# A change to a kernel

A Trainium2 kernel in raw Bass. Each change is traced through the code before it is run; then its result is given, and at the end why.

## The inputs

From the reference program:

~~~python
D_MODEL = 1024
BATCH = 1
SEQ = 256
DEPTH = 2
CHUNK = 64
DN_HEADS = 8
DN_DK = 128
DN_DV = 128
DN_WIDTH = DN_HEADS * DN_DK
CONV_K = 4
SA_HEADS = 8
SA_HD = 128
SA_WIDTH = SA_HEADS * SA_HD
IDX_HEADS = 8
IDX_HD = 64
TOPK_MAX = 256
Q_BLOCK = 128
XA_HEADS = 4
XA_HD = 256
XA_WIDTH = XA_HEADS * XA_HD
N_MEM = 256
ROPE_THETA = 500000.0
ROPE_DIV = 4
D_FF = ((8 * D_MODEL // 3 + 255) // 256) * 256
N_BRANCH = 3
NORM_EPS = 1e-6
IN_SIZES = (DN_WIDTH, DN_WIDTH, DN_HEADS * DN_DV, DN_HEADS * DN_DV, DN_HEADS, DN_HEADS,
            SA_WIDTH, SA_WIDTH, SA_WIDTH, IDX_HEADS * IDX_HD, IDX_HD, IDX_HEADS,
            XA_WIDTH, N_BRANCH * D_MODEL)
N_IN = sum(IN_SIZES)
GRID_W = 64
CTX_LEN = 256
N_EVEN = (DEPTH + 1) // 2
N_ODD = DEPTH // 2
N_MOD = 6
EPS = 1e-6
ROPE_BASE = 10000.0
POOL_WINDOWS = (2, 4, 8, 16)
POOL_GROUP = D_MODEL // 16
POOL_WIDTH = POOL_GROUP * len(POOL_WINDOWS)
DIFF_HEAD_DIM = 64
DIFF_V_DIM = 2 * DIFF_HEAD_DIM
MLA_HEADS = D_MODEL // 128
def setup_inputs(seed=0):
    out = dict(first_inputs(seed))
    for name, value in second_inputs(seed + 1).items():
        if name != "x":
            out[name + "_2"] = value
    return out
def setup_inputs(seed=0):
    import zlib
    import numpy as np
    out = dict(_drawn_inputs(seed))
    spreads = {}
    factors = {'norm_mem': 5.749,
     'dn_norm': 3.416,
     'mod_b_2': 2.856,
     'pool_scale_2': 2.674,
     'q_norm_g_2': 5.73,
     'kv_norm_g_2': 4.273}
    for name, (base, spread) in spreads.items():
        noise = np.random.default_rng([zlib.crc32(name.encode()), seed]).standard_normal(out[name].shape)
        drawn = base * np.exp(spread * noise) if base else spread * noise
        out[name] = __import__('jax').numpy.asarray(drawn.astype(out[name].dtype))
    for name, factor in factors.items():
        out[name] = (out[name] * factor).astype(out[name].dtype)
    return out
~~~

## The kernel

This version passes the check below. Parts that the changes do not touch are left out, as marked.

~~~python
import math
from contextlib import ExitStack
import numpy as np
import concourse.bass as bass
from concourse import mybir
F32 = mybir.dt.float32
I32 = mybir.dt.int32
F32R = mybir.dt.float32r
ACT = mybir.ActivationFunctionType
ALU = mybir.AluOpType
AXX = mybir.AxisListType.X
P = 128
# ... lines 13 to 20 left out
SAH = 8
# ... lines 22 to 26 left out
DH = 6
# ... lines 28 to 31 left out
RING = 6
# ... lines 33 to 52 left out
assert all(n >= min(T, 2 * T // (r + 1)) for r, n in enumerate(ROWS))
TILES = tuple((r, j, ROWS_AT[r] + P * j, min(P, ROWS[r] - P * j)) for r in range(NE) for j in range((ROWS[r] + P - 1) // P))
TILE_AT = tuple(next(n for n, x in enumerate(TILES) if x[0] == r) for r in range(NE))
# ... lines 56 to 58 left out
def rotation(pairs):
    r = np.zeros((P, P), np.float32)
    for out_row, in_row, sign in pairs:
        r[in_row, out_row] = sign
    return r
def make_consts():
# ... lines 65 to 67 left out
    c["ident"] = np.eye(P, dtype=np.float32)
# ... lines 69 to 114 left out
    at, off = {}, 0
    for name, a in parts.items():
        at[name] = (off, a.shape[1])
        off += a.shape[1]
    return np.ascontiguousarray(np.concatenate(list(parts.values()), axis=1)), at
def make_consts_2():
# ... lines 121 to 123 left out
    row, col = (t // 64).astype(np.float32), (t % 64).astype(np.float32)
    inv = (np.float32(10000.0) ** (-np.arange(16, dtype=np.float32) / 16)).astype(np.float32)
    ang = np.zeros((P, T), np.float32)
    for r in range(P):
        ang[r] = (row if r % 64 < 32 else col) * inv[r % 16]
# ... lines 129 to 148 left out
        self.banks = [ctx.enter_context(nc.psum_tensor(f"bank{b}", [P, 512], F32)) for b in range(BANKS)]
# ... lines 150 to 160 left out
    def at(self, stage, tag):
        return self.sem(stage), self.value(stage, tag)
# ... lines 163 to 171 left out
class Engine:
    def __init__(self, counts, eng, name):
        self.c, self.eng, self.name = counts, eng, name
        self.latest = None
    def count(self, stage=None, tag=None, by=1):
        stage = stage or f"{self.name}_step"
        n = self.c.advance(stage, by)
        if tag is not None:
# ... lines 180 to 189 left out
class Tensor(Engine):
    def __init__(self, counts, eng):
        super().__init__(counts, eng, "tensor")
        self.fills, self.turn, self.bank = [1] * BANKS, 0, None
        self.in_turn = BANKS
    def take(self, tag, bank=None):
        if bank is None:
            bank, self.turn = self.turn, (self.turn + 1) % self.in_turn
        held = self.fills[bank]
        self.fills[bank] += 1
        self.c.found[("bank", tag)] = (bank, self.fills[bank])
        self.bank = self.c.banks[bank]
        return self.c.sem(f"bank_read{bank}"), held
    def filled(self, tag):
        return self.count(f"bank_full{self.c.found[('bank', tag)][0]}", tag)
class Stream:
# ... lines 206 to 208 left out
    def add(self, name, source, n, width=SLAB, first=0, split=False):
        self.phases[name] = (source, self.total, n, width, first)
# ... lines 211 to 218 left out
    source, g0, _, _, _ = stream.phases["moe"]
    sync.wait_ge(*c.at("experts_ranked", "all"))
    for r in range(NE):
        at = sync.value_load(slab_of[0:1, r:r + 1], min_val=0, max_val=EXPERT_SLABS * (NE - 1))
# ... lines 223 to 229 left out
def load_stream(sync, stream, ring, c):
    for name, (source, g0, n, width, first) in stream.phases.items():
        if name == "moe":
            continue
        def load(i, slot, before):
            if before is not None:
                sync.wait_ge(c.sem(f"slab_done{slot}"), before)
            index = bass.ds(i, 1)
            sync.dma_start(ring[:, slot, 0:width], source[index].rearrange("a p n -> p (a n)"))\
# ... lines 239 to 252 left out
def gemm_tensor(te, stream, name, ring, tag, rhs, cols, tiles=KT):
    _, g0, n, _, _ = stream.phases[name]
# ... lines 255 to 280 left out
    _, g0, _, _, _ = stream.phases[name]
# ... lines 282 to 294 left out
    _, g0, n, _, _ = stream.phases[name]
# ... lines 296 to 311 left out
    ps = te.bank
    for i in range(tiles):
        last = te.c.nc.tensor.matmul(ps[:, 0:cols], k["ones"], squares[:, i, 0:cols],
                                     start=i == 0, stop=i == tiles - 1)
    last.then_inc(*te.filled(tag))
def norm_scalar(sc, tag, src, squares, root, tiles, cols):
    nc = sc.c.nc
    if sc.last_norm is not None:
# ... lines 320 to 323 left out
    ps = sc.c.bank(tag)
    nc.scalar.activation(root[:, 0:cols], ps[:, 0:cols], ACT.Sqrt, bias=sc.eps[:, 0:1], scale=1.0 / (tiles * P)).then_inc(*sc.emptied(tag))
    sc.last_norm = tag
def norm_vector(ve, tag, src, gain, root, out, tiles, cols, streams=None):
# ... lines 328 to 331 left out
    parts = [(slice(0, cols), gain, None)] if streams is None else streams
    for at, g, _ in parts:
# ... lines 334 to 336 left out
    if streams is not None:
        ins.then_inc(*ve.count())
        ve.eng.wait_ge(*ve.last())
        for at, _, shift in parts:
# ... lines 341 to 343 left out
def raw_high(sc, tag, src, gain, high, i, after):
    sc.eng.wait_ge(*after)
    sc.c.nc.scalar.activation(high[:, i, :], src[:, i, :], ACT.Copy, scale=gain[:, i:i + 1]).then_inc(*sc.count("raw_high", (tag, i)))
# ... lines 347 to 361 left out
        last = ve.c.nc.vector.tensor_tensor(low[:, i, :], hn[:, i, :], high[:, i, :], ALU.subtract)
# ... lines 363 to 366 left out
    ps = te.bank
    for i in range(tiles):
        last = te.c.nc.tensor.matmul(ps[:, 0:cols], k["ones"], squares[:, i, 0:cols], start=i == 0, stop=i == tiles - 1)
# ... lines 370 to 377 left out
def mean_scalar(sc, tag, root, tiles):
    sc.eng.wait_ge(*sc.c.full(tag))
    sc.c.nc.scalar.activation(root, sc.c.bank(tag)[:, 0:T], ACT.Sqrt, bias=sc.eps[:, 0:1], scale=1.0 / (tiles * P))\
# ... lines 381 to 385 left out
def square_pairs(sc, tag, src, squares, ready=None):
# ... lines 387 to 389 left out
        last = sc.c.nc.scalar.activation(squares[:, 2 * j:2 * j + 2, :], src[:, 2 * j:2 * j + 2, :], ACT.Square)
# ... lines 391 to 395 left out
def shifted_tiles(sc, tag, normed, shift, out, first=0, end=KT):
# ... lines 397 to 404 left out
def token_sums(te, k, tag, squares, heads, tiles, bank=None):
    te.eng.wait_ge(*te.take(("sums", tag), bank))
    ps = te.bank
    for p in range(tiles):
        for h in range(heads):
            n = 2 * (heads * p + h)
            last = te.c.nc.tensor.matmul(ps[:, n:n + 2], squares[:, h, p * P:(p + 1) * P], k["ones"][:, 0:2], start=True, stop=True)
    last.then_inc(*te.filled(("sums", tag)))
def token_spread(te, k, tag, values, heads, tiles, per_bank, js=None, bank=None):
    te.eng.wait_ge(*te.c.at("inverse", tag))
    for j in js or range(heads // per_bank):
        te.eng.wait_ge(*te.take(("spread", tag, j), bank))
        ps = te.bank
        for i in range(per_bank):
            for p in range(tiles):
                n = 2 * (heads * p + per_bank * j + i)
                last = te.c.nc.tensor.matmul(ps[:, (tiles * i + p) * P:(tiles * i + p + 1) * P], values[:, n:n + 1].to_broadcast([P, P]),
                                             k["ident"], start=True, stop=True)
        last.then_inc(*te.filled(("spread", tag, j)))
def token_root(sc, tag, values, n, scale):
    sc.eng.wait_ge(*sc.c.full(("sums", tag)))
    sc.c.nc.scalar.activation(values[:, 0:n], sc.c.bank(("sums", tag))[:, 0:n], ACT.Sqrt, bias=sc.eps[:, 0:1], scale=scale)\
        .then_inc(*sc.emptied(("sums", tag)))
# ... lines 428 to 446 stand in the diff
        tiles = x["turn"]
        te.eng.wait_ge(*te.take((tag, "turned", u)))
        ps = te.bank
        for j, (sub, kt) in enumerate(tiles):
            last = nc.tensor.transpose(ps[:, j * P:(j + 1) * P], P_of(u)[:, sub, kt * P:(kt + 1) * P], ident)
        last.then_inc(*te.filled((tag, "turned", u)))
    def out(u):
        x = units[u]
        te.eng.wait_ge(*te.c.empty((tag, "turned", u)))
        te.eng.wait_ge(*te.take((tag, "mixed", u)))
        ps = te.bank
        for col, pairs in x["out"](PT_of(u)):
            for j, (lhsT, rhs) in enumerate(pairs):
# ... lines 460 to 467 stand in the diff
            turned(u - 2)
        if 0 <= u - 3 < n:
            out(u - 3)
ATT_BUF = 3
def att_vector(ve, tag, units, P_of, mx, sm, scale, combine=None, kept=None, beside=None, after=0):
    nc = ve.c.nc
    n = len(units)
    def front(u):
        x = units[u]
        s, nk, subs = P_of(u), x["nk"], x["subs"]
        if x["mask"] is None:
            at = 0
            for b, bank in enumerate(x["logits"]):
                ve.eng.wait_ge(*ve.c.full((tag, "logits", u, b)))
                src = ve.c.bank((tag, "logits", u, b))[:, 0:512].rearrange("p (s k) -> p s k", s=len(bank))[:, :, 0:nk]
                ins = nc.vector.tensor_reduce(mx[:, u % ATT_BUF, at:at + len(bank)], src, AXX, ALU.max)
                at += len(bank)
            ins.then_inc(*ve.count())
            ve.eng.wait_ge(*ve.last())
            nc.vector.tensor_scalar(mx[:, u % ATT_BUF, 0:subs], mx[:, u % ATT_BUF, 0:subs], -scale, None,
# ... lines 488 to 491 left out
        at = 0
        for b, bank in enumerate(x["logits"]):
            ve.eng.wait_ge(*ve.c.full((tag, "logits", u, b)))
            ps = ve.c.bank((tag, "logits", u, b))
            m = len(bank)
            src = ps[:, 0:512].rearrange("p (s k) -> p s k", s=m)[:, :, 0:nk]
            ins = nc.vector.scalar_tensor_tensor(out=s[:, at:at + m, 0:nk], in0=src, scalar=scale,
                                                 in1=x["mask"].unsqueeze(1).to_broadcast([P, m, nk]),
                                                 op0=ALU.mult, op1=ALU.add)
            ins.then_inc(*ve.emptied((tag, "logits", u, b)))
            at += m
        ve.eng.wait_ge(*ve.last())
        nc.vector.tensor_reduce(mx[:, u % ATT_BUF, 0:subs], s[:, 0:subs, 0:nk], AXX, ALU.max).then_inc(*ve.count())
        ve.eng.wait_ge(*ve.last())
        nc.vector.tensor_scalar(mx[:, u % ATT_BUF, 0:subs], mx[:, u % ATT_BUF, 0:subs], -1.0, None,
                                        ALU.mult).then_inc(*ve.count("maxed", (tag, u)))
    def back(u):
        x = units[u]
        s, nk, subs = P_of(u), x["nk"], x["subs"]
        if x["mask"] is None:
            for b in range(len(x["logits"])):
                ve.eng.wait_ge(*ve.c.empty((tag, "logits", u, b)))
        else:
            ve.eng.wait_ge(*ve.c.at("exped", (tag, u)))
        if combine is not None:
            first, second = kept[:, u:u + 1], sm[:, u % ATT_BUF, 1:2]
            nc.vector.reciprocal(second, second).then_inc(*ve.count())
            ve.eng.wait_ge(*ve.last())
            nc.vector.scalar_tensor_tensor(out=second, in0=second, scalar=first, in1=combine, op0=ALU.mult, op1=ALU.mult).then_inc(*ve.count())
            ve.eng.wait_ge(*ve.last())
            nc.vector.scalar_tensor_tensor(out=s[:, 0, 0:nk], in0=s[:, 1, 0:nk], scalar=second, in1=s[:, 0, 0:nk],
                                           op0=ALU.mult, op1=ALU.add).then_inc(*ve.count("probs", (tag, u)))
            return
        r = sm[:, u % ATT_BUF, 0:subs]
        nc.vector.reciprocal(r, r).then_inc(*ve.count())
        ve.eng.wait_ge(*ve.last())
        for j in range(subs):
            ins = nc.vector.tensor_scalar(s[:, j, 0:nk], s[:, j, 0:nk], r[:, j:j + 1], None, ALU.mult)
        ins.then_inc(*ve.count("probs", (tag, u)))
    for u in range(n + 1 + after):
        if u < n:
            front(u)
        if 1 <= u <= n:
# ... lines 535 to 541 stand in the diff
        x = units[u]
        sc.eng.wait_ge(*sc.c.at("maxed", (tag, u)))
        if x["mask"] is None:
            if u >= ATT_BUF:
                sc.eng.wait_ge(*sc.c.full((tag, "turned", u - ATT_BUF)))
            at = 0
            for b, bank in enumerate(x["logits"]):
                ps = sc.c.bank((tag, "logits", u, b))[:, 0:512].rearrange("p (s k) -> p s k", s=len(bank))
                for i in range(len(bank)):
                    total = sm[:, u % ATT_BUF, at:at + 1] if kept is None or at else kept[:, u:u + 1]
                    ins = nc.scalar.activation(P_of(u)[:, at, 0:x["nk"]], ps[:, i, 0:x["nk"]], ACT.Exp, scale=scale,
                                               bias=mx[:, u % ATT_BUF, at:at + 1], accum_out=total)
                    at += 1
                ins.then_inc(*sc.emptied((tag, "logits", u, b)))
            return
        for j in range(x["subs"]):
            ins = nc.scalar.activation(P_of(u)[:, j, 0:x["nk"]], P_of(u)[:, j, 0:x["nk"]], ACT.Exp,
                                       bias=mx[:, u % ATT_BUF, j:j + 1], accum_out=sm[:, u % ATT_BUF, j:j + 1])
        ins.then_inc(*sc.count("exped", (tag, u)))
    def turned(u):
        x = units[u]
        sc.eng.wait_ge(*sc.c.full((tag, "turned", u)))
        ps = sc.c.bank((tag, "turned", u))
        if u >= ATT_BUF:
            sc.eng.wait_ge(*sc.c.full((tag, "mixed", u - ATT_BUF)))
        w = len(x["turn"]) * P
        nc.scalar.activation(PT_of(u)[:, 0:w], ps[:, 0:w], ACT.Copy).then_inc(*sc.emptied((tag, "turned", u)))
    def out(u):
        sc.eng.wait_ge(*sc.c.full((tag, "mixed", u)))
        ps = sc.c.bank((tag, "mixed", u))
# ... lines 572 to 579 stand in the diff
        if 0 <= u - 2 < n:
            turned(u - 2)
        if 0 <= u - 3 < n:
            out(u - 3)
def rounded_tensor(te, stream, name, rounded):
    _, g0, _, _, _ = stream.phases[name]
    s0 = stream.split[name]
    nc, c = te.c.nc, te.c
    high, low = rounded
    def products(q, turn, pairs, ready=None, summed=None, used=True):
        slot, g = (s0 + q) % 3, g0 + q
        te.eng.wait_ge(c.sem(f"slab_done{g % RING}"), turn + (g // RING + 1))
        for out, kk, xh, xl, start, stop in pairs:
            if ready:
                te.eng.wait_ge(*ready(kk))
            wh, wl = high[:, slot, kk * P:(kk + 1) * P], low[:, slot, kk * P:(kk + 1) * P]
            nc.tensor.matmul(out, wh, xh, start=start, stop=False, skip_group_check=True)
            nc.tensor.matmul(out, wl, xh, start=False, stop=False, skip_group_check=True)
# ... lines 598 to 603 left out
def round_high(sc, stream, name, ring, high, own=False):
    _, g0, _, width, _ = stream.phases[name]
    s0 = stream.split[name]
    nc, c = sc.c.nc, sc.c
    def step(q, turn):
# ... lines 609 to 612 left out
        nc.scalar.activation(high[:, s % 3, 0:width], ring[:, g % RING, 0:width], ACT.Copy).then_inc(c.sem("high_ready"), 1)
    return step
def round_low(eng, stream, name, ring, rounded, subtract):
    _, g0, _, width, _ = stream.phases[name]
# ... lines 617 to 619 left out
    def step(q, turn):
        g, s = g0 + q, s0 + q
        eng.eng.wait_ge(c.sem("high_ready"), turn * RING + (s + 1))
        subtract(low[:, s % 3, 0:width], ring[:, g % RING, 0:width], high[:, s % 3, 0:width], ALU.subtract)\
# ... lines 624 to 631 left out
def split_gemm_tensor(te, stream, name, tag, rounded, x, cols=T, part=None, ready=None, tiles=KT):
    _, g0, n, _, _ = stream.phases[name]
# ... lines 634 to 639 left out
    turns = loops(end) if first == 0 and ready is None else 0
# ... lines 641 to 656 left out
    _, g0, n, _, _ = stream.phases[name]
# ... lines 658 to 688 left out
def ffn_tensor(te, stream, name, tag, rounded, x, hidden, steps, raw=None, ready=None, normed=None, between=None, hook=None):
# ... lines 690 to 694 left out
    def gate_up(q, turn, bank, x=x):
# ... lines 696 to 742 left out
def ffn_scalar(sc, stream, name, tag, ring, high, silu, steps, raw=None, hook=None):
# ... lines 744 to 789 left out
    sc.latest = ("silu_ready", s0 + steps)
# ... lines 791 to 859 left out
def tiles_of(r):
    return [(n, j, at, rows) for n, (rank, j, at, rows) in enumerate(TILES) if rank == r]
# ... lines 862 to 871 left out
def experts_tensor(te, stream, rounded, picked, acted, hid, rows_out, spots, ident):
    _, g0, _, _, _ = stream.phases["moe"]
# ... lines 874 to 895 left out
    def turned(r, n, turn):
        te.eng.wait_ge(c.sem("moe_hidden"), turn * 2 + (MOE_CHUNKS * r + n + 1))
        for _, j, at, rows in tiles_of(r):
            ps = c.banks[4 + 2 * ((r + n) % 2) + j]
            for f in range(2):
                last = nc.tensor.transpose(ps[:, f * P:f * P + rows], acted[0:rows, (r + n) % 2, j, f * P:(f + 1) * P], ident[0:rows, 0:rows])
# ... lines 902 to 917 left out
    def scatter(r):
        te.eng.wait_ge(c.sem("moe_rows"), r + 1)
        pairs = [(part, n, j, rows) for n, j, at, rows in tiles_of(r) for part in range(2)]
        for i in range(KT):
            out = c.banks[i // 2][:, T * (i % 2):T * (i % 2 + 1)]
            for m, (part, n, j, rows) in enumerate(pairs):
                last = mm(out, rows_out[part][0:rows, j, i * P:(i + 1) * P], spots[0:rows, n, :], start=m == 0, stop=m == len(pairs) - 1)
# ... lines 925 to 938 left out
def experts_scalar(sc, stream, ring, high, acted, hid, rows_out, row_w):
    _, g0, _, _, _ = stream.phases["moe"]
# ... lines 941 to 950 left out
        for _, j, at, rows in tiles_of(r):
# ... lines 952 to 956 left out
        for _, j, at, rows in tiles_of(r):
# ... lines 958 to 960 left out
    def rows_high(r):
# ... lines 962 to 964 left out
        for n, j, at, rows in tiles_of(r):
            for half in range(2):
                last = nc.scalar.activation(rows_out[0][0:rows, j, 512 * half:512 * (half + 1)], c.banks[2 * j + half][0:rows, :],
                                            ACT.Copy, scale=row_w[0:rows, n:n + 1])
# ... lines 969 to 989 left out
    _, g0, _, _, _ = stream.phases["moe"]
# ... lines 991 to 1000 left out
        for _, j, at, rows in tiles_of(r):
# ... lines 1002 to 1006 left out
        for _, j, at, rows in tiles_of(r):
# ... lines 1008 to 1013 left out
        for n, j, at, rows in tiles_of(r):
# ... lines 1015 to 1052 left out
        last = nc.vector.memset(c.banks[b][:, 0:2], 0.0).then_inc(*ve.emptied(("moe", b)))
def tile_of(a, i):
    return a[:, bass.ds(i, 1), :].rearrange("p a t -> p (a t)")
def program(nc, dram, known):
    ctx = ExitStack()
    c = Counts(nc, ctx, known)
    with ctx:
# ... lines 1060 to 1081 left out
        arena = sb("arena", [P, 33 * T + 28 * T + 8 * 2048 + 1536])
        A = arena[:, 0:33 * T].rearrange("p (k t) -> p k t", t=T)
        Bq = arena[:, 33 * T:61 * T].rearrange("p (k t) -> p k t", t=T)
        W = arena[:, 61 * T:]
# ... lines 1086 to 1098 left out
        sm = lambda o, n: small[:, 256 + o:256 + o + n]
        beta, gneg, y0, y1, y2, gate = sm(0, 16), sm(16, 8), sm(24, 16), sm(40, 16), sm(56, 16), sm(72, 16)
        graw, gexp, bexp, iw = sm(88, 64), sm(152, 64), sm(216, 16), sm(232, 16)
        mx = sm(248, 6).rearrange("p (a b) -> p a b", b=2)
        smx = sm(254, 6).rearrange("p (a b) -> p a b", b=2)
        m8 = sm(264, 8)
        nrm = sm(272, 48)
        C = W[:, 0:24 * T].rearrange("p (k t) -> p k t", t=T)
# ... lines 1107 to 1132 left out
        even_w = (rounded("even_w_high", 23808, 3, SLAB), rounded("even_w_low", 26880, 3, SLAB))
        even_x = (rounded("even_x_high", 8192, KT, 2 * T), rounded("even_x_low", 4096, KT, 2 * T))
        merged_x = (rounded("merged_high", w_at + 14848, KT, T), rounded("merged_low", w_at + 12800, KT, T))
        branches = (A[:, 24:32, :], Bq[:, 16:24, :], C[:, 0:8, :])
        branch_tmp = W[:, 12288:12800].rearrange("p (a t) -> p a t", a=2)
        gates_w = (rounded("gates_w_high", w_at + 2048, 3, SLAB), rounded("gates_w_low", w_at + 5120, 3, SLAB))
        hidden = (rounded("hidden_high", 18432, 2, T), rounded("hidden_low", 18944, 2, T))
        ffn_x = [(rounded(f"ffn_x_high{s}", at, KT, T), rounded(f"ffn_x_low{s}", at + 2048, KT, T))
                 for s, at in enumerate((19456, 24576))]
        silu = arena[:, 23552:24064].rearrange("p (a t) -> p a t", a=2)
        exact = arena[:, 24064:24576].rearrange("p (a t) -> p a t", a=2)
        mtmp = W[:, 0:512].rearrange("p (a t) -> p a t", a=2)
        P_of = lambda u: att_p[:, u % 3]
        PT_of = lambda u: att_t[:, u % 3]
        T2 = 2 * T
        def room(at, tiles, cols):
            return arena[:, at:at + tiles * cols].rearrange("p (k t) -> p k t", t=cols)
        H, hn2, sq2 = room(0, KT, T2), room(4096, KT, T2), room(8192, KT, T2)
# ... lines 1151 to 1161 stand in the diff
        Zo, cqn, ckvn = room(12288, 7, T2), room(15872, 4, T), room(16896, 2, T2)
        QN, KV = room(17920, 12, T), room(20992, 16, T2)
        att_p3 = arena[:, 4096:7168].rearrange("p (r s k) -> p r s k", r=3, s=2)
        att_t3 = arena[:, 15872:17408].rearrange("p (r k) -> p r k", r=3)
        cq_x = (rounded("cq_high", 29184, 4, T), rounded("cq_low", 15872, 4, T))
        ckv_x = (rounded("ckv_high", 30208, 2, T2), rounded("ckv_low", 16896, 2, T2))
        out_w = (rounded("odd_out_w_high", 12288, 3, SLAB), rounded("odd_out_w_low", 29184, 3, SLAB))
        vtok3 = arena[:, 8192:12288].rearrange("p (a n) -> p a n", a=4)
        def placed(name, at, *shape):
            return nc.alloc_sbuf_tensor_at(name, [P, *shape], F32R, offset=at)
        late_x = (placed("late_x_high", squares_at, KT, T), placed("late_x_low", hn_at, KT, T))
        latent_x = (placed("latent_high", hn_at, KT, T), rounded("latent_low", 17920, KT, T))
        n_rows = ROWS_AT[NE]
        xtok = (placed("xtok_high", x_at, 2, D), placed("xtok_low", squares_at, 2, D))
        rows_out = (placed("rows_high", x_at, 2, D), placed("rows_low", squares_at, 2, D))
        hid = (placed("hid_high", hn_at, 2, 2, 2, P), placed("hid_low", hn_at + 4096, 2, 2, 2, P))
        picked = (rounded("picked_high", 4096, KT, n_rows), rounded("picked_low", 4096 + KT * n_rows, KT, n_rows))
        moe_at = 4096 + 2 * KT * n_rows
# ... lines 1180 to 1183 left out
        acted = arena[:, act_at:act_at + 1024].rearrange("p (a j n) -> p a j n", a=2, j=2)
        scr = arena[:, act_at:act_at + 1024]
# ... lines 1186 to 1190 left out
        kept = arena[:, act_at + 1024:act_at + 1024 + 256]
        five, ranked = kept[:, 0:40].rearrange("p (v e) -> p v e", v=5), kept[:, 40:80].rearrange("p (v r) -> p v r", v=5)
        chosen, key, rank_of = kept[:, 80:96], kept[:, 96:104], kept[:, 104:112]
        row_w = kept[:, 112:112 + len(TILES)]
        slab_of = kept[:, 128:136].bitcast(I32)
# ... lines 1196 to 1203 left out
        first_sums, head_eps = small[:, 240:264], small[:, 264:288]
        mx2 = small[:, 504:510].rearrange("p (a b) -> p a b", b=2)
        smx2 = small[:, 510:516].rearrange("p (a b) -> p a b", b=2)
        mod = lambda l, n, s: mods[:, l, 8 * n:8 * n + 8, s]
        both = lambda a, s: slice(0, T) if s == 0 else slice(T, T2)
        def diff_units():
            units = []
            for s in range(2):
                k0, nk = (0, T2) if s == 0 else (T, T)
                for p in range(NP2):
                    for h in range(DH):
                        q = slice(s * T + p * P, s * T + (p + 1) * P)
                        units.append(dict(
                            logits=[[(0, nk, [(Z[64 * j:64 * j + 64, 2 + h, q], Z[64 * j:64 * j + 64, 8 + h, k0:k0 + nk])])]
                                    for j in range(2)],
                            nk=nk, subs=2, mask=None, turn=[(0, kt) for kt in range(nk // P)],
                            out=lambda pt, h=h, nk=nk, k0=k0: [
                                (0, [(vtok2[:, k0 // P + kt, h * P:(h + 1) * P], pt[:, kt * P:(kt + 1) * P])
                                     for kt in range(nk // P)])],
                            dst=(Z[:, 2 + h, q], P)))
            return units
        def latent_units():
            units = []
            for p in range(NP2):
                for h in range(MH):
                    q, r = slice(p * P, (p + 1) * P), slice(64 * (h % 2), 64 * (h % 2) + 64)
                    units.append(dict(
                        logits=[[(0, T2, [(QN[:, h, q], KV[:, h, :]), (QN[r, 8 + h // 2, q], Zo[r, 6, :])])]],
                        nk=T2, subs=1, mask=None, turn=[(0, kt) for kt in range(4)],
# ... lines 1233 to 1235 left out
            return units
# ... lines 1237 to 1254 left out
        stream.add("uq", dram["w_uq"], 12, width=512, split=True)
        stream.add("ukv", dram["w_ukv"], 16, width=256, split=True)
# ... lines 1257 to 1260 left out
        def sa_units(l):
            units = []
            for p in range(NP2):
                for h in range(0, SAH, 2):
                    nk = P * (p + 1)
                    units.append(dict(
                        logits=[[((i * 256), nk, [(Bq[:, h + i, p * P:(p + 1) * P], Bq[:, SAH + h + i, 0:nk])])
# ... lines 1268 to 1274 left out
            return units
        def xa_units(l):
            units = []
            for p in range(NP2):
                for h in range(0, XAH, 2):
                    units.append(dict(
                        logits=[[(i * 256, T, [(C[:, 2 * (h + i) + d, p * P:(p + 1) * P], C[:, 8 + 2 * (h + i) + d, :])
# ... lines 1282 to 1288 left out
            return units
# ... lines 1290 to 1298 left out
        def _(pool):
# ... lines 1300 to 1308 left out
            for dst, name in ((H[:, :, T:T2], "ctx"), (rope[:, :, :].rearrange("p a t -> p (a t)"), "tables2"),
# ... lines 1310 to 1317 left out
        def _(pe):
            te = Tensor(c, pe)
            ident, mm = k["ident"], nc.tensor.matmul
# ... lines 1321 to 1323 left out
            def turn_mods(n):
                pe.wait_ge(*c.at("mods_row", n))
                for i in range(MOD_COLS // P):
                    at = 2 * (n * (MOD_COLS // P) + i)
                    if n % MOD_GROUPS < MODS_ALONE:
                        last = nc.tensor.transpose(mod_bank[:, at:at + 2], mrow[0:2, n % 2, i * P:(i + 1) * P], ident[0:2, 0:2])
# ... lines 1330 to 1332 left out
            def mixed_mod(l, name, q):
# ... lines 1334 to 1341 left out
                for j in range(4):
                    for a, rounded_w in enumerate(gates_w):
# ... lines 1344 to 1359 left out
            for l in range(DEPTH):
# ... lines 1361 to 1380 left out
                for p in range(NP2):
                    last = nc.tensor.transpose(ps[:, p * P:(p + 1) * P], A[:, 32, p * P:(p + 1) * P], ident)
# ... lines 1383 to 1395 left out
                for j, m in enumerate(("upto", "after", "chunk0", "chunk1")):
# ... lines 1397 to 1401 left out
                for g in range(4):
                    p, h0 = g // 2, 4 * (g % 2)
                    for name, at in (("ktok", 8), ("vtok", 16)):
                        pe.wait_ge(*te.take((name, l, g)))
                        ps = te.bank
                        for i in range(4):
                            last = nc.tensor.transpose(ps[:, i * P:(i + 1) * P], A[:, at + h0 + i, p * P:(p + 1) * P], ident)
# ... lines 1409 to 1425 left out
                for g in range(4):
# ... lines 1427 to 1430 left out
                    for i in range(4):
                        last = nc.tensor.transpose(ps[:, i * P:(i + 1) * P], Pl[:, 4 * g + i, :], ident)
                    last.then_inc(*te.filled(("x0", l, g)))
                for lev in range(1, 6):
                    for g in range(4):
# ... lines 1436 to 1445 left out
                        if lev > 1:
                            pe.wait_ge(*te.take(("turn", l, lev, g)))
                            ps = te.bank
                            for i in range(4):
                                last = nc.tensor.transpose(ps[:, i * P:(i + 1) * P], X[:, 4 * g + i, :], ident)
# ... lines 1451 to 1473 left out
                def rope_product(j):
# ... lines 1475 to 1484 left out
                    for i, m in enumerate(mats):
# ... lines 1486 to 1532 left out
                def sparse_values(j):
# ... lines 1534 to 1537 left out
                    for i in range(4):
                        last = nc.tensor.transpose(ps[:, i * P:(i + 1) * P], Bq[:, 16 + h0 + i, kt * P:(kt + 1) * P], ident)
# ... lines 1540 to 1556 left out
                att_tensor(te, k, ("sa", l), sa_units(l), P_of, PT_of, ident)
                pe.wait_ge(*c.at("late_split", (l, 3)))
                split_gemm_tensor(te, stream, f"xq{l}", l, mem_w, late_x)
                for j in range(4):
# ... lines 1561 to 1564 left out
                    for i in range(4):
                        last = nc.tensor.transpose(ps[:, i * P:(i + 1) * P], C[:, 16 + h0 + i, kt * P:(kt + 1) * P], ident)
# ... lines 1567 to 1569 left out
                att_tensor(te, k, ("xa", l), xa_units(l), P_of, PT_of, ident)
# ... lines 1571 to 1603 left out
                products(q, 0, [(bank[:, at], kk, even_x[0][:, kk, at], even_x[1][:, kk, at], kk == 0, kk == KT - 1)
                                for kk in range(KT)], ready, used=used)
            def x_sums(tag, src, bank, ready):
                pe.wait_ge(*te.take(tag, bank=bank))
                for i in range(KT):
                    if i % 2 == 0:
                        pe.wait_ge(*ready(i // 2))
                    last = mm(te.bank[:, 0:T], k["ones"], src[:, i, :], start=i == 0, stop=i == KT - 1)
                last.then_inc(*te.filled(tag))
            pe.wait_ge(*c.at("shift_split", (("e1", 1), KT - 1)))
            for q in range(3):
                pe.wait_ge(*te.take(("even_in", 0, q), bank=(g0 + q) % RING))
                even_slab(q, slice(T, T2), used=False)
                if q == 0:
                    x_sums("e1_plain", sq8, 6, lambda b: c.at("squared", ("e1_plain", b)) if b == 3 else c.at("x_squared", b))
                    x_sums("e1_gained", hn, 7, lambda b: c.at("squared", ("e1_gained", b)))
            for q in range(3):
                even_slab(q, slice(0, T), ready=(lambda kk: c.at("shift_split", (("e1", 0), kk))) if q == 0 else None)
# ... lines 1622 to 1627 stand in the diff
                    pe.wait_ge(*te.take(("axial", j), bank=6))
                    mm(te.bank[:, :].rearrange("p (a t) -> p a t", a=2), rot_ax, Z[:, 2 + 2 * j:4 + 2 * j, 0:T], start=True, stop=True).then_inc(*te.filled(("axial", j)))
                if q in (12, 14):
                    pe.wait_ge(*c.at("pooled", "all"))
                    for j in ((q - 12) // 2,):
                        pe.wait_ge(*te.take(("pool", j), bank=7))
                        mm(te.bank[:, :], pool_w[:, j * P:(j + 1) * P], Z[:, j, :], start=True, stop=True).then_inc(*te.filled(("pool", j)))
# ... lines 1635 to 1646 stand in the diff
            head_bank = te.bank
            def head_sum(u):
# ... lines 1649 to 1655 stand in the diff
            te.in_turn = BANKS
            token_spread(te, k, "heads", nrm, DH, 4, 1)
            def even_out(s, first, end):
                name = f"even_out{s}"
                products = rounded_tensor(te, stream, name, ffn_w)
                at = slice(s * T, (s + 1) * T)
                for q in range(first, end):
                    pe.wait_ge(*te.take((name, 0, q), bank=(stream.phases[name][1] + q) % RING))
                    products(q, 0, [(te.bank[:, 0:T], kk, pooled_high[:, kk, at] if kk < 2 else heads_high[:, kk - 2, at],
                                     mixed_low[:, kk, at], kk == 0, kk == KT - 1) for kk in range(KT)],
                             (lambda kk: c.at("mixed_split", max(kk, 1))) if s == q == 0 else None)
            even_out(0, 0, KT)
            even_out(1, 0, 1)
            folded_mean(te, k, ("e2", 0), root_mix, 6)
            even_out(1, 1, KT)
            for n, (side, sums) in enumerate(((("e2", 1), root_mem), (("o1", 0), root_mix))):
                pe.wait_ge(*c.at("shift_split", (("e2", n), KT - 1)))
                def hook(f):
# ... lines 1674 to 1688 left out
            split_gemm_tensor(te, stream, "ukv", 0, ffn_w, ckv_x, T2, ready=lambda kk: c.at("latent_split", ("ckv", 1)), tiles=2)
# ... lines 1690 to 1698 left out
            for kt in range(4):
                for j in range(2):
                    pe.wait_ge(*te.take(("ovt", kt, j)))
                    ps = te.bank
                    for i in range(4):
                        last = nc.tensor.transpose(ps[:, i * P:(i + 1) * P], KV[:, 8 + 4 * j + i, kt * P:(kt + 1) * P], ident)
# ... lines 1705 to 1707 left out
            att_tensor(te, k, "latent", latent_units(), lambda u: att_p3[:, u % 3], lambda u: att_t3[:, u % 3], ident)
# ... lines 1709 to 1725 left out
            for p in range(NP2):
                for j in range(2):
                    pe.wait_ge(*te.take(("xtok", p, j)))
                    ps = te.bank
                    for i in range(4):
                        last = nc.tensor.transpose(ps[:, i * P:(i + 1) * P], hn[:, 4 * j + i, p * P:(p + 1) * P], ident)
# ... lines 1732 to 1741 left out
            for n, (c0, c1) in enumerate(GATHERS):
# ... lines 1743 to 1756 left out
            for n, (r, j, at, rows) in enumerate(TILES):
# ... lines 1758 to 1760 left out
            for j in range(4):
                pe.wait_ge(*te.take(("spread", j)))
                ps = te.bank
                for i in range(2):
                    for p in range(NP2):
                        w = ranked[:, p, 2 * j + i:2 * j + i + 1].to_broadcast([P, P])
                        last = mm(ps[:, (2 * i + p) * P:(2 * i + p + 1) * P], w, ident, start=True, stop=True)
                last.then_inc(*te.filled(("spread", j)))
            experts_tensor(te, stream, moe_w, picked, acted, hid, rows_out, spots, ident)
            norm_tensor(te, k, "last", sq2, KT, T)
        @block.scalar
        def _(act):
# ... lines 1773 to 1792 left out
            for l in range(DEPTH):
# ... lines 1794 to 1806 left out
                def conv_first(i):
                    act.wait_ge(*c.empty((f"dn{l}", l, i)))
                    af(conv[0][:, i, :], A[:, i, :], ACT.Copy, scale=tap(i)).then_inc(*sc.count("conv_first", (l, i)))
# ... lines 1810 to 1816 left out
                for i in range(DN):
                    if i >= RAW:
# ... lines 1819 to 1821 left out
                        if i < 24:
                            af(conv[i // 8][:, i % 8, :], ps[:, 0:T], ACT.Copy, scale=tap(i)).then_inc(*sc.count("conv_first", (l, i)))
# ... lines 1824 to 1879 left out
                for g in range(4):
# ... lines 1881 to 1887 left out
                    af(DEC, DEC, ACT.Exp, scale=-1.0).then_inc(*sc.count())
# ... lines 1889 to 1957 left out
                att_scalar(sc, ("sa", l), sa_units(l), P_of, PT_of, mx, smx, beside=beside_sparse)
# ... lines 1959 to 1973 left out
                att_scalar(sc, ("xa", l), xa_units(l), P_of, PT_of, mx, smx, 1.0 / 16, beside_memory)
# ... lines 1975 to 2012 left out
                def ffn_hook(f):
                    if f == 2:
                        act.wait_ge(*c.at("second_loaded", "all"))
                        square_pairs(sc, ("e1", 1), H[:, :, T:T2], sq8)
                    if f == 4:
                        mean_scalar(sc, ("e1", 1), root_mem, KT)
                    if f == 6:
                        shifted_tiles(sc, ("e1", 1), hn, mod(0, 0, 1), even_x[0][:, :, T:T2])
# ... lines 2021 to 2028 left out
            for q in range(3):
                even_high(q, 0)
            act.wait_ge(*c.at("shift_split", (("e1", 1), KT - 1)))
            for b in range(4):
                act.wait_ge(*c.empty((DEPTH - 1, "ffn", b)))
                for i in range(2 * b, 2 * b + 2):
                    ins = af(hn[:, i, :], x[:, i, :], ACT.Square, scale=v["norm_final"][:, i:i + 1])
                ins.then_inc(*sc.count("squared", ("e1_gained", b)))
            af(sq8[:, 6:8, :], x[:, 6:8, :], ACT.Square).then_inc(*sc.count("squared", ("e1_plain", 3)))
            act.wait_ge(*c.full("e1_plain"))
            af(root_mix, c.bank("e1_plain")[:, 0:T], ACT.Copy, scale=EPS).then_inc(*sc.count("e1_small", "all"))
            mean_scalar(sc, "e1_plain", root_mem, KT)
            act.wait_ge(*c.empty("e1_gained"))
            af(root_mix, root_mix, ACT.Sqrt, bias=eps[:, 2:3], scale=1.0 / D).then_inc(*sc.count("e1_root", "all"))
            shifted_tiles(sc, ("e1", 0), hn, mod(0, 0, 0), even_x[0][:, :, 0:T])
            for i in range(20):
                act.wait_ge(c.sem("split_used"), stream.split["even_in"] + i + 1)
# ... lines 2046 to 2051 stand in the diff
                    ps = c.bank(("evt", kt, j))
                    af(vtok2[:, kt, 384 * j:384 * (j + 1)], ps[:, 0:384], ACT.Copy).then_inc(*sc.emptied(("evt", kt, j)))
            def head_square(u):
                act.wait_ge(*c.empty(("diff", "mixed", u)))
                at = slice(u // DH * P, (u // DH + 1) * P)
                af(head_sq[:, u % DH, at], Z[:, 2 + u % DH, at], ACT.Square).then_inc(*sc.count("head_squared", u))
            out_high = [round_high(sc, stream, f"even_out{s}", ring, ffn_w[0]) for s in range(2)]
            def beside_heads(u):
                if u >= 4:
                    head_square(u - 4)
                if u in (6, 7, 8):
# ... lines 2063 to 2070 stand in the diff
            shift = lambda l, n, s: mod(l, n, s)
            side = lambda s: H[:, :, s * T:(s + 1) * T]
            for h in range(DH):
                act.wait_ge(*c.at("head_normed", h))
                af(heads_high[:, h, :], Z[:, 2 + h, :], ACT.Copy).then_inc(*sc.count("mixed_high", 2 + h))
            for i in range(KT):
                out_high[(i + 3) // KT]((i + 3) % KT, 0)
                if i % 2:
                    act.wait_ge(*c.empty(("even_out0", 0, i)))
                    ins = af(sq8[:, i - 1:i + 1, :], side(0)[:, i - 1:i + 1, :], ACT.Square)
            ins.then_inc(*sc.count("squared", ("e2", 0)))
            out_high[1](3, 0)
            mean_scalar(sc, ("e2", 0), root_mix, KT)
            for q in range(4, 6):
                out_high[1](q, 0)
            shifted_tiles(sc, ("e2", 0), hn, shift(0, 3, 0), ffn_x[0][0], 0, 4)
            out_high[1](6, 0)
            shifted_tiles(sc, ("e2", 0), hn, shift(0, 3, 0), ffn_x[0][0], 4, KT)
# ... lines 2089 to 2133 left out
            square_pairs(sc, ("ckv", 1), Zo[:, 4:6, T:T2], sq8)
# ... lines 2135 to 2167 left out
            att_scalar(sc, "latent", latent_units(), lambda u: att_p3[:, u % 3], lambda u: att_t3[:, u % 3], mx2, smx2, 192 ** -0.5, latent_high)
# ... lines 2169 to 2187 left out
            for n, (c0, c1) in enumerate(GATHERS):
# ... lines 2189 to 2196 left out
        def _(dve):
# ... lines 2198 to 2246 left out
            for l in range(DEPTH):
# ... lines 2248 to 2279 left out
                for q in range(3, DN + SA):
# ... lines 2281 to 2309 left out
                    if l == 0 and q == DN + 20:
                        dve.wait_ge(*c.at("cond_silu", "all"))
                        copy(cond4[:, :, 0:2], cond[:, :, :]).then_inc(*ve.count())
                        tt(fold4[:, :], k["ident"][0:4, 0:2], k["ident"][0:4, 2:4], ALU.add).then_inc(*ve.count())
# ... lines 2314 to 2334 left out
                for g in range(4):
# ... lines 2336 to 2364 left out
                    tt(Pl[:, s4, :], k["ident"].unsqueeze(1).to_broadcast([P, 4, P]), mk, ALU.subtract).then_inc(*ve.count("inv0", (l, g)))
# ... lines 2366 to 2489 left out
                att_vector(ve, ("sa", l), sa_units(l), P_of, mx, smx, P ** -0.5)
                split_gemm_rest(ve, stream, f"xq{l}", ring, mem_w, tt)
                att_vector(ve, ("xa", l), xa_units(l), P_of, mx, smx, 1.0 / 16)
# ... lines 2493 to 2547 left out
                def ffn_hook(f):
                    if f == 2:
                        fold(ve, ("e1", 1), sq8, root_mem)
                    if f == 3:
# ... lines 2552 to 2558 left out
                        for n, (at_l, at, g) in enumerate(((0, 1, "norm1"), (0, 4, "norm2"), (1, 1, "norm1"), (1, 4, "norm2"))):
# ... lines 2560 to 2565 left out
                    if f == 5:
                        dve.wait_ge(*c.at("rooted", ("e1", 1)))
                        scaled_tiles(ve, ("e1", 1), H[:, :, T:T2], gains[:, 1, :], root_mem, hn)
                    if f == 7:
                        shifted_low(ve, ("e1", 1), hn, mod(0, 0, 1), even_x[0][:, :, T:T2], even_x[1][:, :, T:T2])
# ... lines 2571 to 2655 left out
            def axial_step(j):
# ... lines 2657 to 2663 left out
                tt(xx, xx, t, ALU.add).then_inc(*ve.count("axial_done", j))
# ... lines 2665 to 2693 left out
            def beside_heads(u):
# ... lines 2695 to 2698 left out
            att_vector(ve, "diff", diff_units(), lambda u: att_p2[:, u % 3], mx2, smx2, 64 ** -0.5, combine=lamb[:, 4:5], kept=first_sums,
                       beside=beside_heads)
            stt(out=head_eps, in0=first_sums, scalar=EPS, in1=first_sums, op0=ALU.mult, op1=ALU.mult).then_inc(*ve.count())
            dve.wait_ge(*c.full(("sums", "heads")))
            dve.wait_ge(*ve.last())
            stt(out=nrm[:, 0:8 * DH:2], in0=c.bank(("sums", "heads"))[:, 0:8 * DH:2], scalar=1.0 / P, in1=head_eps,
                op0=ALU.mult, op1=ALU.add).then_inc(*ve.emptied(("sums", "heads")))
            dve.wait_ge(*c.at("head_roots", "all"))
            nc.vector.reciprocal(nrm[:, 0:8 * DH:2], nrm[:, 0:8 * DH:2]).then_inc(*ve.count("inverse", "heads"))
            for h in range(DH):
# ... lines 2709 to 2715 left out
            mixed_rest(1 + DH, 2 + DH, heads_high[:, DH - 1:DH, :])
# ... lines 2717 to 2830 left out
            att_vector(ve, "latent", latent_units(), lambda u: att_p3[:, u % 3], mx2, smx2, 192 ** -0.5, beside=latent_low, after=4)
# ... lines 2832 to 2913 left out
            for n, (c0, c1) in enumerate(GATHERS):
# ... lines 2915 to 2921 left out
            for n, (r, j, at, rows) in enumerate(TILES):
# ... lines 2923 to 2934 left out
    kt, n = w.shape[0] // P, w.shape[1] // P
# ... lines 2936 to 2940 left out
def lay_out(i):
    sizes = (1024, 1024, 1024, 1024, 8, 8, 1024, 1024, 1024, 512, 64, 8, 1024, 3072)
    at = np.concatenate([[0], np.cumsum(sizes)])
# ... lines 2944 to 2990 left out
    for j, n in enumerate(("lambda_q1", "lambda_k1", "lambda_q2", "lambda_k2")):
# ... lines 2992 to 3040 left out
~~~

## The check

Each version is built for the chip and then run in the instruction-level simulator with its race detector on. The run must end, and the outputs must be finite and agree with the reference within bounds. A version can fail by a data race, a semaphore race, a deadlock, NaN or inf, wrong values, a read of memory that it has not written, or a refusal by the build. The simulator fills memory that was never written with NaN and refuses most reads of bytes that still belong to an earlier tile.

## Change 1, to the kernel above

~~~diff
--- before.py
+++ after.py
@@ -428,19 +428,20 @@
 def token_inverse(ve, tag, values, n):
     ve.eng.wait_ge(*ve.c.empty(("sums", tag)))
     ve.c.nc.vector.reciprocal(values[:, 0:n], values[:, 0:n]).then_inc(*ve.count("inverse", tag))
-def att_tensor(te, k, tag, units, P_of, PT_of, ident, beside=None):
+def att_logits(te, tag, units, u, banks=None):
+    nc = te.c.nc
+    x = units[u]
+    for b, bank in enumerate(x["logits"]):
+        te.eng.wait_ge(*te.take((tag, "logits", u, b), bank=banks[b] if banks else None))
+        ps = te.bank
+        for col, width, pairs in bank:
+            for j, (lhsT, rhs) in enumerate(pairs):
+                last = nc.tensor.matmul(ps[:, col:col + width], lhsT, rhs, start=j == 0,
+                                        stop=j == len(pairs) - 1)
+        last.then_inc(*te.filled((tag, "logits", u, b)))
+def att_tensor(te, k, tag, units, P_of, PT_of, ident, beside=None, begun=0):
     nc = te.c.nc
     n = len(units)
-    def logits(u):
-        x = units[u]
-        for b, bank in enumerate(x["logits"]):
-            te.eng.wait_ge(*te.take((tag, "logits", u, b)))
-            ps = te.bank
-            for col, width, pairs in bank:
-                for j, (lhsT, rhs) in enumerate(pairs):
-                    last = nc.tensor.matmul(ps[:, col:col + width], lhsT, rhs, start=j == 0,
-                                            stop=j == len(pairs) - 1)
-            last.then_inc(*te.filled((tag, "logits", u, b)))
     def turned(u):
         x = units[u]
         te.eng.wait_ge(*te.c.at("probs", (tag, u)))
@@ -460,8 +461,8 @@
                 last = nc.tensor.matmul(ps[:, col:col + P], lhsT, rhs, start=j == 0, stop=j == len(pairs) - 1)
         last.then_inc(*te.filled((tag, "mixed", u)))
     for u in range(n + 3):
-        if u < n:
-            logits(u)
+        if begun <= u < n:
+            att_logits(te, tag, units, u)
         if beside:
             beside(u)
         if 0 <= u - 2 < n:
@@ -535,7 +536,7 @@
             back(u - 1)
         if beside:
             beside(u)
-def att_scalar(sc, tag, units, P_of, PT_of, mx, sm, scale=None, beside=None, kept=None):
+def att_scalar(sc, tag, units, P_of, PT_of, mx, sm, scale=None, beside=None, kept=None, early=None):
     nc = sc.c.nc
     n = len(units)
     def exps(u):
@@ -572,8 +573,11 @@
         dst, cols = units[u]["dst"]
         src = ps[:, 0:cols] if dst.ndim == 2 else ps[:, 0:cols].rearrange("p (a b) -> p a b", b=P)
         nc.scalar.activation(dst, src, ACT.Copy).then_inc(*sc.emptied((tag, "mixed", u)))
+    if early is not None:
+        exps(early)
+        return
     for u in range(n + 3):
-        if u < n:
+        if u < n and (u or kept is None):
             exps(u)
         if beside:
             beside(u)
@@ -1151,11 +1155,11 @@
         Z = room(12288, 20, T2)
         mix_silu, mix_exact = H[:, 0:2, 0:T], H[:, 2:4, 0:T]
         axial_t = [squares[:, 512 * i:512 * (i + 1)].rearrange("p (a t) -> p a t", a=2) for i in range(2)]
-        att_p2 = arena[:, 22528:25600].rearrange("p (r s k) -> p r s k", r=3, s=2)
+        att_p2 = arena[:, 30208:33280].rearrange("p (r s k) -> p r s k", r=3, s=2)
         att_t2 = arena[:, 25600:27136].rearrange("p (r k) -> p r k", r=3)
         vtok2 = arena[:, 27136:30208].rearrange("p (a n) -> p a n", a=4)
         pools = [arena[:, 30208 + 1088 * i:30208 + 1088 * (i + 1)].rearrange("p (s e t) -> p s e t", s=2, e=2) for i in range(3)]
-        head_sq = room(30208, DH, T2)
+        head_sq = room(22528, DH, T2)
         pooled_high, heads_high = rounded("pooled_high", 10240, 2, T2), rounded("heads_high", 24576, DH, T2)
         mixed_low = rounded("mixed_low", 12288, KT, T2)
         odd_ctx = room(10240, KT, T)
@@ -1622,6 +1626,12 @@
             for q in range(3, 20):
                 pe.wait_ge(*te.take(("even_in", 0, q), bank=(g0 + q) % RING))
                 even_slab(q, slice(0, T2))
+                if q == 17:
+                    pe.wait_ge(*c.at("axial_done", 5))
+                    att_logits(te, "diff", diff_units(), 0, (6, 7))
+                if q == 19:
+                    for u in (1, 2):
+                        att_logits(te, "diff", diff_units(), u, [(g0 + 18 + 2 * u + b) % RING for b in range(2)])
                 if q >= 5 and q % 2 and q < 17:
                     j = (q - 5) // 2
                     pe.wait_ge(*c.empty(("even_in", 0, 2 + 2 * j + 1)))
@@ -1635,12 +1645,11 @@
             for kt in range(4):
                 for j in range(2):
                     pe.wait_ge(*c.empty(("even_in", 0, 19)))
-                    pe.wait_ge(*te.take(("evt", kt, j)))
+                    pe.wait_ge(*te.take(("evt", kt, j), bank=(6, 7, (g0 + 18) % RING, (g0 + 19) % RING)[(2 * kt + j) % 4]))
                     ps = te.bank
                     for i in range(3):
                         last = nc.tensor.transpose(ps[:, i * P:(i + 1) * P], Z[:, 14 + 3 * j + i, kt * P:(kt + 1) * P], ident)
                     last.then_inc(*te.filled(("evt", kt, j)))
-            pe.wait_ge(*c.at("axial_done", 5))
             pe.wait_ge(*c.empty(("evt", 3, 1)))
             te.in_turn, te.turn = BANKS - 1, te.turn % (BANKS - 1)
             pe.wait_ge(*te.take(("sums", "heads"), bank=BANKS - 1))
@@ -1649,7 +1658,7 @@
                 pe.wait_ge(*c.at("head_squared", u))
                 return mm(head_bank[:, 2 * u:2 * u + 2], head_sq[:, u % DH, u // DH * P:(u // DH + 1) * P], k["ones"][:, 0:2], start=True, stop=True)
             att_tensor(te, k, "diff", diff_units(), lambda u: att_p2[:, u % 3], lambda u: att_t2[:, u % 3], ident,
-                       lambda u: u >= 5 and head_sum(u - 5))
+                       lambda u: u >= 5 and head_sum(u - 5), begun=3)
             for u in range(4 * DH - 2, 4 * DH):
                 last = head_sum(u)
             last.then_inc(*te.filled(("sums", "heads")))
@@ -2046,6 +2055,9 @@
                 af(Z[:, i, :], c.banks[(stream.phases["even_in"][1] + i) % RING][:, :], ACT.Copy).then_inc(*sc.emptied(("even_in", 0, i)))
                 if i + 3 < 20:
                     even_high(i + 3, 0)
+            diff_scalar = lambda **how: att_scalar(sc, "diff", diff_units(), lambda u: att_p2[:, u % 3], lambda u: att_t2[:, u % 3],
+                                                   mx2, smx2, 64 ** -0.5, kept=first_sums, **how)
+            diff_scalar(early=0)
             for kt in range(4):
                 for j in range(2):
                     act.wait_ge(*c.full(("evt", kt, j)))
@@ -2063,8 +2075,7 @@
                     out_high[0](u - 6, 0)
                 if u == 10:
                     af(pooled_high[:, :, :], Z[:, 0:2, :], ACT.Copy).then_inc(*sc.count("mixed_high", 1))
-            att_scalar(sc, "diff", diff_units(), lambda u: att_p2[:, u % 3], lambda u: att_t2[:, u % 3], mx2, smx2, 64 ** -0.5,
-                       beside_heads, kept=first_sums)
+            diff_scalar(beside=beside_heads)
             head_square(4 * DH - 1)
             act.wait_ge(*c.empty(("sums", "heads")))
             af(nrm[:, 0:8 * DH:2], nrm[:, 0:8 * DH:2], ACT.Sqrt).then_inc(*sc.count("head_roots", "all"))
~~~

### Trace

**Step 1. The hunks.**
- `att_logits` is lifted out of `att_tensor` and takes optional banks; `att_tensor` gains `begun`.
- `att_scalar` gains `early`, which runs one `exps` and returns. The main loop skips u = 0 when `kept` is given.
- `att_p2` moves from 22528..25600 to 30208..33280, and `head_sq` moves to 22528..25600 (float offsets).
- Tensor: logits of unit 0 after slab 17 in banks 6 and 7, and units 1 and 2 after slab 19 in ring banks. The `axial_done` wait moves to q = 17.
- Tensor: `evt` takes fixed banks, and `att_tensor` runs with `begun=3`.
- Scalar: `diff_scalar(early=0)` before the `evt` copies, and `diff_scalar(beside=beside_heads)` in place of the old call.

**Step 2. Are the operands of the early logits ready?** Unit 0 (s = 0, p = 0, h = 0) reads Z tiles 2 and 8, keys over 512 columns. Units 1 and 2 read tiles 3, 9 and 4, 10. Columns 0:T of tiles 2..13 are rotated by axial steps 0..5, and `pe.wait_ge(*c.at("axial_done", 5))` covers all six, since `axial_done` is counted by one engine in turn. The ctx columns come only from the scalar copies. `take` for q = 14 uses the bank of q = 8, so it waits for the read of tile 8; q = 15, 16 and 17 do so for tiles 9, 10 and 11. Tiles 2..5 were waited for at q = 8..11. All six tiles are in place.

**Step 3. Can the wait at q = 17 block for ever?** The tensor queue has issued slabs up to 17 and axial 5 (q = 15: j = 5). Vector needs axial 5 full, which depends on `c.empty(("even_in", 0, 13))`, and the scalar queue reaches i = 13 with slabs up to 13. If Vector first makes the low parts of slabs 18 and 19, it needs `high_ready` for 19. `even_high(19)` is issued at i = 16, when slab 16 is used. Nothing in that chain asks for slab 18. Vector's own loop around `axial_step` is left out, so only its visible dependencies are checked.

**Step 4. Banks 6 and 7 at q = 17.** Bank 6 last held axial 5, whose result is consumed before `axial_done`. Bank 7 last held pool j = 1, issued at q = 14. Who empties bank 7? The printed scalar loop goes straight from i = 19 to the `evt` copies, with no pool read, and GpSimd cannot read PSUM, so the reader is Vector. The old eight `evt` takes rotated over all eight banks before the diff logits, so that read already preceded `att_vector`. Its exact position is left out. The wait itself is sound, as `take` returns `c.sem(f"bank_read{bank}"), held`.

**Step 5. Ring banks at q = 19.** For u = 1, (g0+20, g0+21) % 6 are the banks of q = 14 and 15. For u = 2, (g0+22, g0+23) % 6 are those of q = 16 and 17. Slabs 18 and 19 keep the other two. The scalar copies of 14..17 need only `split_used` up to 18, already issued. There is no double use.

**Step 6. The `evt` banks.** The index (2kt+j) % 4 gives 6, 7, bank18, bank19, then the same again. The first take of 6 waits for unit 0's logits to be emptied, done by `diff_scalar(early=0)`. That waits for `maxed` 0, from `front(0)` on Vector, which needs both logits banks full: issued at q = 17. Scalar runs the early call before any wait on `evt` full, so no cycle appears. Had it come after those copies, `evt` (0,0) would have starved; it does not. The second round waits for the scalar copies of the first. For bank 7, `sums` waits for `evt` (2,1), its last holder.

**Step 7. The rotation after the prefix.** `te.turn` is now not advanced by `evt` or by six logits takes. Call it t, in 0..6. At u = 2 `turned(0)` takes t, possibly a bank holding unit 1 or 2. Scalar at u = 1 does `exps(1)`, at u = 2 `exps(2)`, and only then `turned(0)`, so these banks are released first. Their `maxed` values come from `front(1)` and `front(2)`; `back(0)` and `back(1)` wait only for logits emptied. At u = 3 the tensor queue takes t+1, t+2 for logits 3, t+3 for turned 1, t+4 for mixed 0. At u = 4 it takes t+5, t+6, then t again for turned 2, after scalar's `turned(0)`. At the end u = n..n+2 adds no logits. Every unit's logits are made once: 0, 1, 2 early, 3..23 in the loop.

**Step 8. Scalar's skipped trip.** `if u < n and (u or kept is None)` skips only unit 0 of diff; sa, xa and latent have `kept` None and still run unit 0. `beside(0)` still runs. In `exps(3)`, the wait for `full((tag, "turned", 0))` guards slot 0 of `att_p2`. Vector's `back(0)` wrote it before `probs` 0, which `turned(0)` waited for.

**Step 9. One bank, two readers.** Do Vector's max and scalar's Exp overlap on bank 6? The PSUM page of the Trainium skill says even two reads by different engines on one bank and quadrant collide. `maxed` is counted after both reductions and `exps` waits for it, so they are apart. The next write into bank 6 waits for the Exp's `emptied`.

**Step 10. The swapped memory.** New `att_p2` at 30208..33280 lies on `pools` (30208..33472) and ends inside the arena of 33536. Tensor waits `pooled` all at q = 12, before the logits at 17 that Exp 0 depends on, so the pooling is over. `even_w_low` ends at 26880+3072 = 29952 (the spacing 26880-23808 gives 1024 per slab), and `vtok2` ends at 30208. Neither touches it. Any unprinted user of this range late in the slab loop cannot be seen.

New `head_sq` at 22528..25600 overlaps `even_w_high` from 23808. Its first write, `head_square(0)`, waits for `mixed` 0, long after slab 19. It also overlaps `heads_high` (24576..27648) in tiles 4 and 5. `heads_high` is written after `head_normed`, which follows `inverse` heads and so `full(("sums", "heads"))`, incremented after the last `head_sum` read. `att_t2` starts at 25600, adjacent only. Z ends at 22528.

The `even_out` weights are rounded from u = 6 on, when both ranges were already occupied in the old layout too, by the opposite tenants. The swap therefore opens no new overlap there.

**Step 11. Small buffers and names.** `first_sums` column 0, `mx2` and `smx2` slot 0 are written slightly earlier, after `maxed` or `front(0)`. Vector's `back(0)` waits for both logits banks emptied before reading the sums. `banks[b]` works for tuple and list, and bank number 0 is kept apart from None by `if bank is None`. Operands are as before, so no new engine rule arises.

**Step 12. Weighing.** No fault is found. The riskiest new access is the early Exp into `att_p2` over `pools`, closed by `pe.wait_ge(*c.at("pooled", "all"))` at q = 12 ahead of the logits. The next is the blocking wait at q = 17, closed by axial 5 needing nothing beyond slab 16. What remains open is Vector's unprinted order and any unprinted tenant of the range. The forecast is a pass.

Verdict before the run: it passes the check (chance of passing: 83 in 100).

### Result

The version passed the check. It also gave the right result on a Trainium2 chip.

## Why change 1 passed

A near version deadlocked:

~~~text
DeadlockException: Deadlock detected!
simulate(): machine quiescent with 24 timeline(s) still parked — deadlock:
  core 0 I-1128: parked on SemWait { wait: SyncWait { sync_type: semaphore, id: 110, ant_name: Some("slab_done2"), wait_mode: sem_ge_imm, wait_value: Some(89), wait_reg: None }, receive_overhead_ns: 0 }
  core 0 I-14546: parked on SemWait { wait: SyncWait { sync_type: semaphore, id: 120, ant_name: Some("bank_read5"), wait_mode: sem_ge_imm, wait_value: Some(111), wait_reg: None }, receive_overhead_ns: 29 }
[cut]
~~~

From that version to this one:

~~~diff
--- before.py
+++ after.py
@@ -1646,5 +1646,5 @@
                 for j in range(2):
                     pe.wait_ge(*c.empty(("even_in", 0, 19)))
-                    pe.wait_ge(*te.take(("evt", kt, j)))
+                    pe.wait_ge(*te.take(("evt", kt, j), bank=(6, 7, (g0 + 18) % RING, (g0 + 19) % RING)[(2 * kt + j) % 4]))
                     ps = te.bank
                     for i in range(3):
~~~

After `if q == 19`, units 1 and 2 hold the four ring banks of slabs 14 to 17. Scalar frees them only in `exps(1)` and `exps(2)`, inside `diff_scalar(beside=beside_heads)`, which follows the eight `evt` copies. Each copy waits at `act.wait_ge(*c.full(("evt", kt, j)))`. An `evt` transpose in one of those banks would therefore wait for Scalar while Scalar waits for it.

`bank=(6, 7, (g0 + 18) % RING, (g0 + 19) % RING)[(2 * kt + j) % 4]` keeps all eight takes off those banks. Unit 0's banks 6 and 7 are freed by `diff_scalar(early=0)` before the copies, and the banks of slabs 18 and 19 by their `even_in` copies.

The near version's `te.take(("evt", kt, j))` rotates. Eight takes over eight banks meet all four held banks, whatever the starting turn. Its I-14546 is parked on `bank_read5` at 111, likely such a take. The park on `slab_done2` is likely downstream, since no further slab is used. The rule comes from the code: where Scalar itself frees the bank, the bank wait must be met by a read issued before Scalar's own wait on that fill.

The trace in hindsight. The forecast was right. Steps 5 and 6 decided it: the held banks are those of slabs 14 to 17, and `evt` gets the other four. Step 6 traced only unit 0's release; it never said that units 1 and 2 stay held through all eight copies, which is what the explicit banks guard against. Step 12 ranked the `att_p2` move first and omitted this risk, so the real one is closed only in part. Steps 3, 4 and 10 rested partly on left-out lines: Vector's order around `axial_step`, the reader of the pool bank, and the place of the `even_out` weights. The pass settles these doubts for the simulator, and the chip gave the right result.

To carry over. When matmuls are issued early and their banks are freed only in a later loop of another engine, list the banks held meanwhile and check that no fill which that engine awaits before the loop takes one of them, least of all by rotation.
